# A change to a kernel

A Trainium2 kernel in raw Bass. Each change is traced through the code before it is run; then its result is given, and at the end why.

## The inputs

From the reference program:

~~~python
D_MODEL = 1024
BATCH = 1
SEQ = 512
DEPTH = 2
GRID_W = 64
CTX_LEN = 256
MIX_WIDTH = D_MODEL
RET_WIDTH = MIX_WIDTH // 2
RET_HEADS = 8
RET_HEAD_DIM = RET_WIDTH // RET_HEADS
FOURIER_WIDTH = MIX_WIDTH // 4
FOURIER_GROUPS = 4
CONV_WIDTH = MIX_WIDTH // 4
CONV_GROUPS = 4
CHUNK = 128
ROPE_BASE = 10000.0
FFN_HIDDEN = ((8 * D_MODEL // 3 + 127) // 128) * 128
EPS = 1e-6
Q0 = 0
K0 = Q0 + RET_WIDTH
V0 = K0 + RET_WIDTH
G0 = V0 + RET_WIDTH
F0 = G0 + RET_WIDTH
CB0 = F0 + FOURIER_WIDTH
CC0 = CB0 + CONV_WIDTH
CH0 = CC0 + CONV_WIDTH
IN_WIDTH = CH0 + CONV_WIDTH
kernel_name = 'hybrid_retention_fourier_shortconv_dit'
_drawn_inputs = setup_inputs
def setup_inputs(seed: int = 0) -> dict:
    key = jax.random.key(seed)
    ks = jax.random.split(key, 14)
    f32 = jnp.float32
    def nrm(k, shape, scale):
        return jax.random.normal(k, shape, f32) * scale
    base = np.log(2.0 ** (5.0 + np.arange(RET_HEADS)) - 1.0).astype(np.float32)
    return {
        'x': nrm(ks[0], (BATCH, SEQ, D_MODEL), 1.0),
        'c': nrm(ks[1], (BATCH, D_MODEL), 1.0),
        'ctx': nrm(ks[2], (BATCH, CTX_LEN, D_MODEL), 1.0),
        'c_ctx': nrm(ks[3], (D_MODEL,), 1.0),
        'w_mod': nrm(ks[4], (DEPTH, D_MODEL, 6 * D_MODEL), D_MODEL ** -0.5),
        'b_mod': nrm(ks[5], (DEPTH, 6 * D_MODEL), 0.02),
        'w_in': nrm(ks[6], (DEPTH, D_MODEL, IN_WIDTH), D_MODEL ** -0.5),
        'ret_decay_logit': jnp.asarray(base) + nrm(ks[7], (DEPTH, 2, RET_HEADS), 0.1),
        'mix_conv_w': nrm(ks[8], (DEPTH, 3, CONV_WIDTH), 3 ** -0.5),
        'w_out': nrm(ks[9], (DEPTH, MIX_WIDTH, D_MODEL), MIX_WIDTH ** -0.5),
        'ffn_w_up': nrm(ks[10], (DEPTH, D_MODEL, 2 * FFN_HIDDEN), D_MODEL ** -0.5),
        'ffn_conv_w': nrm(ks[11], (DEPTH, 3, 2 * FFN_HIDDEN), 3 ** -0.5),
        'ffn_w_down': nrm(ks[12], (DEPTH, FFN_HIDDEN, D_MODEL), FFN_HIDDEN ** -0.5),
        'final_norm_g': 1.0 + nrm(ks[13], (D_MODEL,), 0.05),
    }
def setup_inputs(seed=0):
    import zlib
    import numpy as np
    out = dict(_drawn_inputs(seed))
    spreads = {}
    factors = {}
    for name, (base, spread) in spreads.items():
        noise = np.random.default_rng([zlib.crc32(name.encode()), seed]).standard_normal(out[name].shape)
        drawn = base * np.exp(spread * noise) if base else spread * noise
        out[name] = __import__('jax').numpy.asarray(drawn.astype(out[name].dtype))
    for name, factor in factors.items():
        out[name] = (out[name] * factor).astype(out[name].dtype)
    return out
~~~

## The kernel

This version passes the check below. Parts that the changes do not touch are left out, as marked.

~~~python
import concourse.bass as bass
from concourse import mybir
from concourse.alu_op_type import AluOpType as ALU
import numpy as np
P = 128
T, C = 512, 256
TC = T + C
D = 1024
KB = D // P
DEPTH = 2
H, HD = 8, 64
HB = H * HD // P
# ... lines 13 to 63 left out
def split_ready(s, half):
    if type(s) is int and s == 0:
        return 2 + 4 * half
    if type(s) is int and s == 1:
        return 4 + 4 * half
    return 4 * s + 2 + 2 * half
# ... lines 70 to 109 left out
def front_highs(s, half):
    l = int(s >= PLAN[1, "kvq"])
    return 4 * l + 2 * (s - PLAN[l, "out"]) + half + 1
# ... lines 113 to 115 left out
MIXER_TAIL = 4
# ... lines 117 to 122 left out
def retention_plan(l):
    c0, c1 = NLC, NLC + 1
    items = [("state", (c0, None, 4), (c1, None, 4)), ("state", (c1, 4, 0), (c0, 4, 3))]
    if l == 0:
        items += [("chunk", c0, T, slice(HD, P), 4), ("chunk", c1, T + CH, slice(0, HD), 4)]
    pairs = [("state", (c, c, c + 1), (NLC - 1 - c, NLC - 1 - c, NLC - 2 - c)) for c in range(NLC - 1)]
    chunk = [("chunk", c, c * CH, slice(0, P), c) for c in range(NLC)]
# ... lines 130 to 138 left out
def mixer_plan(l):
# ... lines 140 to 160 left out
    half = MIXER_TAIL // 2
    return plan + tiles[used:used + half] + [("channels", 0), ("channels", 1)] + tiles[used + half:]
def build_program(nc, io):
# ... lines 164 to 175 left out
    raw = [new(f"raw{i}", [P, 8 * P]) for i in range(2)]
# ... lines 177 to 257 left out
    def vz(n, d):
        return vz_early[2 * n + d] if n < VALUES_EARLY else vz_late[d]
    V_ORDER = [0, 1, 4, 5, 2, 3]
    def key_bank(c):
        return aux((c + 2) % 4)
    def in_halves(p, ncol):
        return pair[p][:, :].rearrange("p (i c) -> p i c", i=2)[:, :, 0:HALF] if ncol == TC else pair[p][:, 0:ncol]
    def halves(ap, ncol):
        return ap.rearrange("p (i c) -> p i c", i=2) if ncol == TC else ap
    def pieces(a, b, ncol):
        if ncol < TC:
            return [(a, b, a)]
        cuts = [(a, min(b, HALF), a)] if a < HALF else []
        return cuts + ([(max(a, HALF), b, BANK + max(a, HALF) - HALF)] if b > HALF else [])
    def by_block(bank):
        return bank.rearrange("p (b i) -> p b i", b=HB)
    sem = nc.alloc_semaphore
    def vec(name, i):
        return vecs[:, vec_at[name] + i:vec_at[name] + i + 1]
    def vec_dyn(name, i):
        return vecs[:, bass.ds(i + vec_at[name], 1)]
    def mod(l, st, kind, b):
        i = mod_col(l, kind, b)
        return modv[:, st, i:i + 1]
    loaded = [sem(f"slab_loaded{i}") for i in range(2)]
    split = sem("slab_split")
    done = sem("slab_done")
    part_done, part_added = sem("first_part_done"), sem("first_part_added")
    half_done = [sem(f"half_slab_done{i}") for i in range(2)]
    drained = [sem(f"pair_drained{i}") for i in range(2)]
    c_loaded, c_ready = sem("c_loaded"), sem("c_ready")
    x_loaded = [sem(f"x_loaded{i}") for i in range(4)]
    consts_loaded = sem("consts_loaded")
    c_cols_loaded, first_loaded = sem("c_cols_loaded"), sem("first_consts_loaded")
    start_loaded = [sem(f"start_mods_loaded{i}") for i in range(8)]
    start_used, start_rows_ready = sem("start_weights_used"), sem("start_rows_ready")
    start_turned, start_ready = sem("start_mods_turned"), sem("start_mods_ready")
    mod_loaded = [sem(f"mod_loaded{i}") for i in range(2)]
    mod_used, mods_ready = sem("mod_used"), sem("mods_ready")
    fills = sem("fills_done")
    out_ready, out_stored = sem("out_ready"), sem("out_stored")
    rot_loaded = [sem(f"rot_loaded{i}") for i in range(2)]
    ld_ready = sem("ld_ready")
    dve_chain = sem("dve_chain")
    S = []
    for l in range(DEPTH):
        names = ["decay_exp", "decay_ready", "roped", "tr_done", "v_moved", "k_moved", "conv_done", "mid_ready", "vz_ready",
                 "u_done", "state_ready", "qxi_ready", "scores_done", "St_ready", "o_done", "o_copied", "osq_ready",
                 "hsum_done", "hrs_ready", "hrinv_ready", "hbc_done", "o_ready", "G_done", "G_hi_ready", "G_split",
                 "four_ready", "y_ready", "y_hi", "y_split", "tv_ready", "tg_ready", "silu_ready",
                 "p_ready", "hid_hi_ready", "hid_ready"] + (["x1_ctx", "x2_ctx"] if l == 0 else [])
        S.append({n: sem(f"{n}_{l}") for n in names})
    norms = {n: {k: sem(f"{k}_{n}") for k in ("sq_ready", "sq_added", "nt_ready", "hi_ready", "h_ready")
                 + (("sums_done", "rs_ready", "rinv_ready", "rbc_ready", "odd_sq_ready", "sq_summed")
                        if n == "n1_0" else ())}
# ... lines 313 to 318 stand in the diff
            norms[n][k] = shared
    def layer_cols(l):
        return [(0, 0, T), (1, T, TC)] if l == 0 else [(0, 0, T)]
    def drained_by(s):
        even = s - s % 2
        return drained[s % 2], pair_uses(even) + 1
    block = nc.Block()
    with block:
        @block.sync
        def _(sp):
            def load_slab(s, p):
                sp.dma_start(raw[p][:, :], io["slabs"][s, :, :]).then_inc(loaded[p], 16)
            def load_slabs(first, n):
                with sp.Fori(0, n) as i:
                    for p in range(2):
                        sp.wait_ge(split, 4 * (first + p - 1) + 8 * i)
                        load_slab(first + p + 2 * i, p)
            def load_mods(m, n):
                for j in range(m, m + n):
                    if j >= 2:
                        sp.wait_ge(mod_used, j - 1)
                    sp.dma_start(mod_slot[j % 2][:, :], io["mods"][j, :, :]).then_inc(mod_loaded[j % 2], 16)
            def load_x(j):
                sp.dma_start(x[:, 2 * j:2 * j + 2, :], io["x"][:, 2 * j:2 * j + 2, :]).then_inc(x_loaded[j], 16)
            def load_start(b):
                if b >= START_SLOTS:
                    sp.wait_ge(start_used, start_place(b) + 1)
                sp.dma_start(start_slot[start_place(b)][:, :, :], io["start_mods"][b, :, :, :])\
                    .then_inc(start_loaded[b], 16)
# ... lines 348 to 356 stand in the diff
            for dst, src in ((rope_cos[:, :], tab[:, 0:T]), (rope_sin[:, :], tab[:, T:2 * T]),
                             (expo[:, :, :].rearrange("p a b -> p (a b)"), tab[:, 2 * T:2 * T + 6 * CH]),
                             (chan[:, :], tab[:, 1792:2048])):
                sp.dma_start(dst, src).then_inc(consts_loaded, 16)
            m = 0
            for s in range(2, 3 * HB + 2):
                sp.wait_ge(split, split_ready(s - 2, 1))
                load_slab(s, s % 2)
                if s == 2:
                    for i, name in enumerate(("c", "c_ctx")):
                        sp.dma_start(c_b[:, i, :], io[name].to_broadcast([P, D])).then_inc(c_loaded, 16)
                load_mods(m, MODS_SLAB.get(s, 0))
                m += MODS_SLAB.get(s, 0)
            assert m == MODS_KVQ
            s = 3 * HB + 2
            load_slabs(s, (PLAN[0, "dft"] + NLF - s) // 2)
            for s in range(PLAN[0, "dft"] + NLF, PLAN[0, "out"] + 2):
                sp.wait_ge(split, 4 * (s - 1))
                if narrow(s):
                    sp.dma_start(raw[s % 2][:, 0:4 * P], io["slabs"][s, :, 0:4 * P]).then_inc(loaded[s % 2], 16)
                else:
                    load_slab(s, s % 2)
            sp.wait_ge(S[0]["o_ready"], NLC + NCC)
            load_mods(m, MODS_FIRST_OUT[0])
            m += MODS_FIRST_OUT[0]
            for i in range(KB // 2):
                for p in range(2):
                    s = PLAN[0, "out"] + 2 + 2 * i + p
                    sp.wait_ge(split, 4 * (s - 1))
                    load_slab(s, p)
                    if i + 1 < KB // 2:
                        load_mods(m, MODS_FIRST_OUT[i + 1] // 2)
                        m += MODS_FIRST_OUT[i + 1] // 2
            for s in range(PLAN[0, "up", 0] + 2, PLAN[1, "kvq"] + 2):
                sp.wait_ge(split, 4 * (s - 1))
                load_slab(s, s % 2)
                load_mods(m, MODS_AT.get(s - 2, 0))
                m += MODS_AT.get(s - 2, 0)
            def swap(src, slab, unit):
                p = unit % 2
                sp.wait_ge(*drained_by(slab))
                if unit >= 2:
                    sp.wait_ge(S[1]["roped"], unit - 1)
                for g in range(4):
                    a, b = 32 * g, 32 * (g ^ 1)
                    sp.dma_start(rot[p][a:a + 32, :], src[b:b + 32]).then_inc(rot_loaded[p], 16)
            kv, last = PLAN[1, "kvq"], q_slab(1, HB - 1) + 4
            units = {k_slab(1, j): (kT[:, j, 0:T], j) for j in range(HB)}
            units.update({q_slab(1, j): (Y[:, j, 0:T], HB + j) for j in range(HB)})
            for s in range(kv + 2, last):
                sp.wait_ge(split, 4 * (s - 1))
                load_slab(s, s % 2)
                if s in (kv + 3, kv + 5):
                    load_mods(m, MODS_LAST)
                    m += MODS_LAST
                if s - 3 in units:
                    swap(units[s - 3][0], s - 3, units[s - 3][1])
            assert MOD_START + m == n_mod
            s = last
            if s % 2:
                sp.wait_ge(split, 4 * (s - 1))
                load_slab(s, 1)
                s += 1
            load_slabs(s, (PLAN["end"] - s) // 2)
            for part, (_, a, b) in enumerate(norm_parts("final")):
                for k in range(0, KB, part + 1):
                    sp.wait_ge(out_ready, KB * part + k + 1)
                    sp.dma_start(io["out"][k, :, a:b], fin[:, k, a:b]).then_inc(out_stored, 16)
            sp.wait_ge(out_stored, 16 * 2 * KB)
        @block.gpsimd
        def _(pool):
            nc.gpsimd.memset(eps[:, :], EPS).then_inc(fills, 1)
            nc.gpsimd.memset(ones[:, :], 1.0).then_inc(fills, 1)
            pool.wait_ge(fills, 2)
            def split_half(s, half):
                if half and narrow(s):
# ... lines 433 to 439 stand in the diff
                elif n:
                    pool.wait_ge(done, s - 1)
                if out_front(s):
                    pool.wait_ge(front_high, front_highs(s, half))
                else:
                    nc.gpsimd.tensor_scalar(w_hi[p][:, a:b], raw[p][:, a:b], 1.0, 1.0, ALU.mult, ALU.mult).then_inc(split, 1)
                    pool.wait_ge(split, split_ready(s, half) - 1)
                nc.gpsimd.tensor_tensor(w_lo[p][:, a:b], raw[p][:, a:b], w_hi[p][:, a:b].bitcast(fp32),
                                        ALU.subtract).then_inc(split, 2 if out_front(s) else 3 if narrow(s) else 1)
            def lows(name):
                for part, (_, a, b) in enumerate(norm_parts(name)):
                    for k in POOL_LOWS[part]:
                        n = KB * part + k
                        pool.wait_ge(shifted, pool_lows_before(name, part, k) + 1)
                        nc.gpsimd.tensor_tensor(h_lo[:, k, a:b], nt_ring[n % NT][:, a:b], h_hi[:, k, a:b].bitcast(fp32),
                                                ALU.subtract).then_inc(pool_low, 1)
            behind = {PLAN[0, "up", 0] + 2: "n2_0", PLAN[1, "kvq"] + 2: "n1_1", PLAN[1, "up", 0] + 2: "n2_1"}
            for s in range(PLAN["end"]):
                if s in behind:
                    lows(behind[s])
                if s == 0:
                    for half in range(2):
                        for p in range(2):
                            split_half(p, half)
                elif s > 1:
                    for half in range(2):
                        split_half(s, half)
        @block.scalar
        def _(act):
            tab = io["tables"]
            act.dma_start(c_cols[:, :, :], io["c_cols"]).then_inc(c_cols_loaded, 16)
            for dst, src in ((vecs[:, :], io["vecs"]), (ident_small[:, :], tab[:, 2048:2048 + P + 172])):
                act.dma_start(dst, src).then_inc(first_loaded, 16)
            act.wait_ge(c_cols_loaded, 16)
            nc.scalar.activation(c_cols[:, :, :], c_cols[:, :, :], ACT.Silu).then_inc(c_ready, 1)
            act.wait_ge(fills, 2)
            def decays(l):
                s, o = S[l], l * 24
                if l:
                    act.wait_ge(S[0]["hid_ready"], NHB)
                act.wait_ge(consts_loaded, 16 * (4 + l))
                act.wait_ge(ld_ready, 3)
                for d, dst in ((0, mask), (1, eb)):
                    for hh in range(H):
                        nc.scalar.activation(dst[:, hh % 2, hh // 2, :], expo[:, 2 * d, :], ACT.Exp,
                                             scale=ld[:, o + 8 * d + hh:o + 8 * d + hh + 1]).then_inc(s["decay_exp"], 1)
                for d in range(2):
                    for b in range(HB):
                        q = o + 16 + 4 * d + b
                        nc.scalar.activation(xi[:, d, b, :], expo[:, 4 + d, :], ACT.Exp, scale=ld[:, q:q + 1])\
                            .then_inc(s["decay_exp"], 1)
                    nc.scalar.activation(zeta[:, d, :], ld[:, o + 8 * d:o + 8 * d + 8], ACT.Exp,
                                         scale=small[:, 2 + d:3 + d]).then_inc(s["decay_exp"], 1)
                for d in range(2):
                    r = slice(HD * d, HD * d + HD)
                    nc.scalar.activation(cdec[r, :], ld[r, o + 8 * d:o + 8 * d + 8], ACT.Exp, scale=float(CH))\
                        .then_inc(s["decay_exp"], 1)
            def move_start_rows(b):
                act.wait_ge(start_used, b + 1)
                if b >= 2:
                    act.wait_ge(start_turned, b - 1)
                nc.scalar.activation(start_rows[b % 2][:, :], aux(0)[:, 0:2 * P], ACT.Copy).then_inc(start_rows_ready, 1)
            def norm(name, ncol, l, sh, x_ready):
                s = norms[name]
                nc.scalar.activation(root_probe[:, :], eps[:, :], ACT.Sqrt)
                for k in range(0, KB, 2):
                    x_ready(k)
                    if k >= 4:
                        act.wait_ge(s["sq_summed"], k - 3)
                    nc.scalar.activation(sq_ring[k % 4][:, 0:ncol], x[:, k, 0:ncol], ACT.Square).then_inc(s["sq_ready"], 1)
                act.wait_ge(s["sums_done"], 1)
                w = group_tokens(0, ncol)
                nc.scalar.activation(both_roots[:, 0:w], aux(2)[:, 0:w], ACT.Sqrt, bias=eps[:, 0:1], scale=1.0 / D)\
                    .then_inc(s["rs_ready"], 1)
                move_start_rows(0)
                if sh is None:
                    return
                cols = [(0, 0, T)] + ([(1, T, TC)] if ncol == TC else [])
                for k in range(KB):
                    for st, a, b in cols:
                        act.wait_ge(s["nt_ready"], len(cols) * k + st + 1)
                        nc.scalar.activation(h_hi[:, k, a:b], nt[k % 2][:, a:b], ACT.Identity,
# ... lines 522 to 528 stand in the diff
                (_, _, mid), (_, _, ncol) = parts = norm_parts(name)
                def square(k, a, b):
                    if k >= 3:
                        act.wait_ge(s["sq_added"], k - 2)
                    nc.scalar.activation((sq[k % 2] if k else sq_sum)[:, a:b], x[:, k, a:b], ACT.Square)\
                        .then_inc(s["sq_ready"], 1)
                def root(part):
                    w = group_tokens(*parts[part][1:])
                    act.wait_ge(s["sums_done"], at_ + part + 1)
                    nc.scalar.activation(roots[:, part, 0:w], part_sum(part, slice(0, P), w), ACT.Sqrt,
                                         bias=eps[:, 0:1], scale=1.0 / D).then_inc(s["rs_ready"], 1)
                def high(part, k):
                    st, a, b = parts[part]
                    n = KB * part + k
                    act.wait_ge(s["nt_ready"], n + 1)
                    made = nt_ring[n % NT][:, a:b]
                    if k in POOL_LOWS[part]:
                        nc.scalar.activation(h_hi[:, k, a:b], made, ACT.Identity, bias=mod(l, st, sh, k))\
                            .then_inc(s["hi_ready"], 1)
                        nc.scalar.activation(made, made, ACT.Identity, bias=mod(l, st, sh, k)).then_inc(shifted, 1)
                        return
                    nc.scalar.activation(h_hi[:, k, a:b], made, ACT.Identity, bias=mod(l, st, sh, k))\
                        .then_inc(s["hi_ready"], 1)
                for k in range(KB - 2):
                    x_ready(k)
                    if k == 0:
                        nc.scalar.activation(root_probe[:, :], eps[:, :], ACT.Sqrt)
                    square(k, 0, ncol)
                for k in (KB - 2, KB - 1):
                    act.wait_ge(part_added, at_ + k - (KB - 3))
                    square(k, 0, mid)
                root(0)
                act.wait_ge(*drained_by(first + KB - 2))
                square(KB - 2, mid, ncol)
                if sh is not None:
                    high(0, 0)
                    high(0, 1)
                act.wait_ge(*drained_by(first + KB - 1))
                square(KB - 1, mid, ncol)
                if sh is None:
                    root(1)
                    return
                high(0, 2)
                high(0, 3)
                root(1)
                for part in range(2):
                    for k in range(4 * (1 - part), KB):
                        high(part, k)
            def x_after(first_slab, ctx):
                def ready(k):
                    act.wait_ge(*drained_by(first_slab + k))
                    if ctx is not None:
                        act.wait_ge(ctx[0], ctx[1] + k + 1)
                return ready
            for l in range(DEPTH):
# ... lines 584 to 630 left out
                for j in range(HB):
# ... lines 632 to 634 left out
                    elif j == 3:
# ... lines 636 to 639 left out
                def gate(j):
                    slab, p = PLAN[l, "g"] + j, j % 2
                    act.wait_ge(done, slab + 1)
                    if j >= 2:
                        act.wait_ge(s["y_ready"], j - 1)
                    nc.scalar.activation(halves(sg[p][:, 0:nlat], nlat), in_halves(p, nlat), ACT.Silu)\
                        .then_inc(drained[p], 1)
                n = 0
                for step in mixer_plan(l):
                    if step[0] == "tile":
                        _, phase, j, k = step
                        if k < KB - 1:
                            continue
                        slab = PLAN[l, phase] + j
                        if phase == "cch" and j % 2 == 0:
                            copy_out(slab, z[:, j // 2, 0:nlat], nlat)
                        elif phase == "cbf":
                            copy_out(slab, Y[:, (4 if j % 2 else 6) + j // 2, 0:nlat], nlat)
                        elif phase == "g" and j < 2:
                            act.wait_ge(s["conv_done"], FB)
                            gate(j)
                    elif step[0] == "out":
                        col = step[2]
                        act.wait_ge(s["o_done"], n + 1)
                        nc.scalar.activation(Y[:, 0:HB, col:col + CH], by_block(aux(2)), ACT.Copy)\
                            .then_inc(s["o_copied"], 1)
                        nc.scalar.activation(osq[:, :, :], by_block(aux(2)), ACT.Square).then_inc(s["osq_ready"], 1)
                    elif step[0] == "sums":
                        act.wait_ge(s["hsum_done"], n + 1)
                        nc.scalar.activation(roots[:, 0, :], aux(3)[:, 0:CH], ACT.Sqrt, bias=eps[:, 0:1], scale=1.0 / HD)\
                            .then_inc(s["hrs_ready"], 1)
                        n += 1
                if l == 0:
                    act.wait_ge(s["o_ready"], n)
                    for i, name in enumerate(("c", "c_ctx")):
                        act.dma_start(c_b[:, i, :], io[name].to_broadcast([P, D])).then_inc(c_loaded, 16)
                    act.dma_start(expo[:, :, :].rearrange("p a b -> p (a b)"), tab[:, 2 * T:2 * T + 6 * CH])\
                        .then_inc(consts_loaded, 16)
                def output_hi(k):
                    if k < HB:
                        act.wait_ge(s["y_ready"], k + 1)
                    elif k == 4:
                        act.wait_ge(s["four_ready"], FB * (2 if l == 0 else 1))
                    elif k == 6:
                        act.wait_ge(s["conv_done"], FB)
                        act.wait_ge(done, PLAN[l, "g"] + HB)
                    nc.scalar.activation(h_hi[:, k, 0:nlat], Y[:, k, 0:nlat], ACT.Copy).then_inc(s["y_hi"], 1)
                for n in range(dft_slabs(l)):
                    act.wait_ge(s["G_done"], n + 1)
                    nc.scalar.activation(G_hi[:, n, :], aux(n % 2), ACT.Copy).then_inc(s["G_hi_ready"], 1)
                    if n < 2:
                        gate(2 + n)
                    else:
                        output_hi(Y_ORDER[n - 2])
                def high_weights(s, half):
                    p, n = s % 2, s // 2
                    a, b = half * 4 * P, (half + 1) * 4 * P
                    if half == 0:
                        act.wait_ge(loaded[p], 16 * (n + 1))
                    if half == 0 and not narrow(s - 2):
                        act.wait_ge(half_done[p], n)
                    else:
                        act.wait_ge(done, s - 1)
                    nc.scalar.activation(w_hi[p][:, a:b], raw[p][:, a:b], ACT.Copy).then_inc(front_high, 1)
                for k in Y_ORDER[dft_slabs(l) - 2:]:
                    output_hi(k)
                    for p, half in HIGH_BEHIND.get(k, ()):
                        high_weights(PLAN[l, "out"] + p, half)
                if l == 0:
                    act.wait_ge(c_loaded, 64)
                    nc.scalar.activation(c_b[:, :, :], c_b[:, :, :], ACT.Silu).then_inc(c_ready, 1)
                norm_in_parts(f"n2_{l}", PLAN[l, "out"], SH2,
                              x_after(PLAN[l, "out"], (s["x1_ctx"], 0) if l == 0 else None))
                u = 0
                for g, n in enumerate(GROUPS):
                    s0 = PLAN[l, "up", g]
                    def hidden(i, first):
                        by_stream = l == 0 and first
                        def made(p):
                            return pair[p][:, 0:nlat] if by_stream else in_halves(p, nlat)
                        def kept(t):
                            return t[:, 0:nlat] if by_stream else halves(t[:, 0:nlat], nlat)
                        act.wait_ge(done, s0 + 1 + 2 * i)
                        if not first:
                            act.wait_ge(s["hid_ready"], u + i)
                        w = (l * 2 * NHB + u) * 3 + 1 + 3 * i
                        nc.scalar.activation(kept(tv), made(0), ACT.Copy, scale=vec_dyn("ffnw", w))\
                            .then_inc(s["tv_ready"], 1)
                        act.wait_ge(done, s0 + 2 + 2 * i)
                        nc.scalar.activation(kept(tg), made(1), ACT.Copy,
                                             scale=vec_dyn("ffnw", w + 3 * NHB)).then_inc(s["tg_ready"], 1)
                        act.wait_ge(drained[1], pair_uses(s0) + 1 + i)
                        nc.scalar.activation(tg[:, 0:nlat], tg[:, 0:nlat], ACT.Silu).then_inc(s["silu_ready"], 1)
                        act.wait_ge(s["p_ready"], u + 1 + i)
                        nc.scalar.activation(hid_hi[:, i, 0:nlat], tv[:, 0:nlat], ACT.Copy)\
                            .then_inc(s["hid_hi_ready"], 1)
                    hidden(0, u == 0)
                    with act.Fori(1, n) as i:
                        hidden(i, False)
                    u += n
            norm_in_parts("final", PLAN[1, "down", 2], None, x_after(PLAN[1, "down", 2], None))
            for k in range(1, KB, 2):
                act.wait_ge(out_ready, KB + k + 1)
                act.dma_start(io["out"][k, :, C:T], fin[:, k, C:T]).then_inc(out_stored, 16)
        @block.vector
        def _(dve):
            steps = [0]
            def chain(ins, base=None):
                steps[0] += 1
                ins.then_inc(dve_chain, 1)
                dve.wait_ge(dve_chain, steps[0] if base is None else base + steps[0])
            def mod_dots(j, slab, scratch=aux01):
                col = MOD_START + j
                if j:
                    dve.wait_ge(mod_used, j)
                for st in range(mod_streams(col)):
# ... lines 756 to 941 left out
            for l in range(DEPTH):
# ... lines 943 to 955 left out
                for j in range(HB):
# ... lines 957 to 969 left out
                    elif j == 1:
# ... lines 971 to 1005 left out
                def decayed(n):
                    for d, (_, prev, to) in enumerate(pairs[n][1:]):
                        r = slice(HD * d, HD * d + HD)
# ... lines 1009 to 1011 left out
                def decayed_queries(n):
                    _, _, col, rows, _ = chunks[n]
                    for d in query_directions(rows):
                        for hh in range(2):
                            to, r = slice(HD * d, HD * d + HD), slice(HD * hh, HD * hh + HD)
# ... lines 1017 to 1032 left out
                for at_, item in enumerate(plan):
# ... lines 1034 to 1051 left out
                    if item[0] == "state":
# ... lines 1053 to 1057 left out
                        else:
                            for d, (_, prev, to) in enumerate(item[1:]):
                                r = slice(HD * d, HD * d + HD)
# ... lines 1061 to 1065 left out
                        elif n_state < len(pairs):
# ... lines 1067 to 1086 left out
                    elif name == "sums":
                        dve.wait_ge(s["hrs_ready"], n_chunk + 1)
                        nc.vector.reciprocal(roots[:, 1, :], roots[:, 0, :]).then_inc(s["hrinv_ready"], 1)
                    elif name == "roots":
# ... lines 1091 to 1237 left out
        def _(pe):
# ... lines 1239 to 1252 left out
            def tile(p, s, n, order, hi, lo, cols, ready):
# ... lines 1254 to 1259 left out
                t = slice(n * P, n * P + P)
# ... lines 1261 to 1300 left out
            def start_mods(b):
                pe.wait_ge(start_loaded[b], 16)
                if b:
                    pe.wait_ge(start_rows_ready, b)
                for k in range(KB):
                    g = k % 4 * CG
                    ins = nc.tensor.matmul(aux(0)[g:g + CG, 0:2 * P], c_cols[:, k, :], start_slot[start_place(b)][:, k, :],
                                           start=k < 4, stop=k >= 4)
                ins.then_inc(start_used, 1)
            def keep_busy(n):
                for _ in range(n):
                    nc.tensor.matmul(pair[0][:, 0:2 * P], x[:, 0, 0:P], x[:, 1, 0:2 * P], start=True, stop=True)
            def turn_mods(b):
                pe.wait_ge(start_rows_ready, b + 1)
                if b:
                    pe.wait_ge(start_ready, 2 * b)
                for kind in range(2):
                    ins = nc.tensor.matmul(aux(1)[:, 4 * b + 2 * kind:4 * b + 2 * kind + 2],
                                           start_rows[b % 2][:, kind * P:kind * P + P], small[:, 6:8], start=True, stop=True)
                ins.then_inc(start_turned, 1)
            def slabs(first, n, *rest):
# ... lines 1322 to 1336 left out
            def part_tile(p, s, n, order, hi, lo, name, part, ready, halves_=(0, 1, 2)):
# ... lines 1338 to 1345 left out
                w = slice(n * P, n * P + P)
# ... lines 1347 to 1352 left out
                if part == 1 and 2 in halves_:
                    if n == 3:
                        ins.then_inc(half_done[p], 1)
                    elif n == len(order) - 1:
                        ins.then_inc(done, 1)
                return ins
            def part_sums(name, part):
                s = norms[name]
                _, a, b = norm_parts(name)[part]
                for i, (buf, wait) in enumerate(((sq_sum, (s["sq_added"], KB - 2 + part)),
# ... lines 1363 to 1365 left out
                    for g in range(P // CG):
                        ins = nc.tensor.matmul(part_sum(part, slice(g * CG, g * CG + CG), w),
# ... lines 1368 to 1375 left out
            def spread_by_rows(banks, rows, w):
                for g in range(P // CG):
                    r = slice(g * CG, g * CG + CG)
# ... lines 1379 to 1386 left out
            def slabs_into_norm(first, order, hi, lo, cols, ready, name, free, turns=None):
                rest = (order, hi, lo, cols, ready)
                first_pair(first, *rest, turns or last_late(len(order), 5 if name in NORMS[:2] else 4), turns is not None)
                slabs(first + 2, KB // 2 - 2, *rest)
# ... lines 1391 to 1404 left out
                        if p and n == ROOTS_AT:
                            part_roots(name, 0)
                        part_tile(p, s0 + p, n, *one, 1, None)
                if name == "final":
                    part_sums(name, 1)
                    part_roots(name, 1)
            def pair_behind_norm(first, name):
                s, uses = norms[name], pair_uses(first)
                one = (all_k, h_hi, h_lo, name)
                def ready(part, n):
                    return (s["hi_ready"], KB * part + n + 1), low_ready(norms, pool_low, name, part, n)
                turns = in_turns(KB, HIGH_LAG)
                for n in range(len(turns) + LOW_LAG):
                    if n < len(turns):
                        p, k = turns[n]
                        if k == 0:
                            begin(p, first + p, uses)
                        part_tile(p, first + p, k, *one, 0, ready, (0, 1))
                        if turns[n] == SUMS_BEHIND:
                            part_sums(name, 1)
                        if turns[n] == ROOTS_BEHIND:
                            part_roots(name, 1)
                    if n >= LOW_LAG:
                        p, k = turns[n - LOW_LAG]
                        part_tile(p, first + p, k, *one, 0, ready, (2,))
                for p in range(2):
                    lag = 0 if p else SECOND_LAG
                    for n in range(KB + lag):
                        if n < KB:
                            part_tile(p, first + p, n, *one, 1, ready, (0, 1))
                        if n >= lag:
                            part_tile(p, first + p, n - lag, *one, 1, ready, (2,))
            def spread_roots(name, part):
                s, at_ = norms[name], group_tokens(0, T) * part
                w = group_tokens(*layer_cols(0)[part][1:])
                pe.wait_ge(s["rinv_ready"], part + 1)
                spread(aux(2 + part), both_roots[:, at_:at_ + w], w).then_inc(s["rbc_ready"], 1)
            pe.wait_ge(fills, 2)
            all_k = list(range(KB))
            for l in range(DEPTH):
                s = S[l]
                both, lat = [(0, HALF), (HALF, TC)], [(0, T)]
                cols = both if l == 0 else lat
                n1, n2 = norms[f"n1_{l}"], norms[f"n2_{l}"]
                if l == 0:
                    pe.wait_ge(x_loaded[0], 16)
                    keep_busy(3)
                    for k in range(KB):
                        sum_squares("n1_0", k)
                        if k in (3, 5):
                            keep_busy(k // 2)
                    pe.wait_ge(c_ready, 1)
                    start_mods(0)
                    pe.wait_ge(first_loaded, 16 * 2)
                    spread_roots("n1_0", 0)
# ... lines 1460 to 1467 stand in the diff
                kv_rest = (all_k, h_hi, h_lo, both, parts_ready(n1["hi_ready"], n1["h_ready"], 2))
                if l == 0:
# ... lines 1470 to 1481 stand in the diff
                def values(j):
                    slab_ = v_slab(l, j)
                    pe.wait_ge(split, 4 * slab_ + 2)
                    if j == 0:
                        pe.wait_ge(*drained_by(k_slab(l, 1)))
                        pe.wait_ge(n1["nt_ready"], 2 * KB)
                    for half in range(2):
                        if half:
                            pe.wait_ge(split, 4 * slab_ + 4)
                        k, w = 2 * j + half, slice(half * 4 * P, (half + 1) * 4 * P)
                        for c in range(NLC + NCC):
                            t = slice(c * P, c * P + P)
                            for n, (xt, wt) in enumerate(((h_hi, w_hi), (h_hi, w_lo), (h_lo, w_hi))):
                                ins = nc.tensor.matmul(v_bank(c), xt[:, k, t], wt[1][:, w], start=k == 0 and n == 0,
                                                       stop=k == KB - 1 and n == 2)
                        ins.then_inc(done if half else half_done[1], 1)
                def turn_keys(c):
                    if c < 4:
                        pe.wait_ge(s["v_moved"], c + 2)
                    else:
                        pe.wait_ge(s["k_moved"], c - 3)
                    for b in range(HB):
                        ins = nc.tensor.transpose(key_bank(c)[:, b * P:b * P + P], kT[:, b, c * CH:c * CH + CH], ident[:, :])
                    ins.then_inc(s["tr_done"], 1)
                for n in range(2, 3 * HB):
                    if n in V_SLABS:
                        values(V_SLABS.index(n))
                        continue
                    p, sl = n % 2, k0 + n
                    uses = both if n in K_SLABS else cols
                    begin(p, sl, pair_uses(sl - p))
                    if n == Q_SLABS[2]:
                        pe.wait_ge(s["roped"], HB)
                    for k in range(KB):
                        tile(p, sl, k, all_k, h_hi, h_lo, uses, None)
                        if n == Q_SLABS[2] and k >= KB - KEYS_EARLY:
                            turn_keys(k - (KB - KEYS_EARLY))
                        elif n == Q_SLABS[3] and k < NLC + NCC - KEYS_EARLY:
                            turn_keys(KEYS_EARLY + k)
                n_state = n_chunk = n_queries = n_scores = 0
                def channels(n):
                    if n >= 2:
                        pe.wait_ge(s["G_split"], n - 1)
                    bank = aux(n % 2)
                    for b in range(FB):
                        if n < NLF:
                            even, odd = Y[:, 4 + b, n * P:n * P + P], ct[:, b * T // 2 + n * P:b * T // 2 + n * P + P]
                            nc.tensor.matmul(bank[:, 2 * b * P:(2 * b + 1) * P], even, chan[:, 0:P],
                                             start=True, stop=True)
                            ins = nc.tensor.matmul(bank[:, (2 * b + 1) * P:(2 * b + 2) * P], odd, chan[:, P:2 * P],
                                                   start=True, stop=True)
                        else:
                            col = T + (n - NLF) * P
                            ins = nc.tensor.matmul(bank[:, b * 2 * P:(b + 1) * 2 * P], Y[:, 4 + b, col:col + P],
# ... lines 1536 to 1542 left out
                for item in mixer_plan(l):
# ... lines 1544 to 1550 left out
                    if item[0] == "state":
                        if n_state == 0:
                            pe.wait_ge(s["k_moved"], NLC + NCC)
                        elif n_state > 1:
# ... lines 1555 to 1573 left out
                    if name == "scores":
# ... lines 1575 to 1581 left out
                        for b in range(HB):
                            for hh in range(2):
                                r = slice(HD * hh, HD * hh + HD)
# ... lines 1585 to 1587 left out
                    elif name == "out":
# ... lines 1589 to 1600 left out
                        for b in range(HB):
                            for hh in range(2):
                                r = slice(HD * hh, HD * hh + HD)
# ... lines 1604 to 1607 left out
                    elif name == "sums":
# ... lines 1609 to 1614 left out
                    else:
                        pe.wait_ge(s["hrinv_ready"], n_chunk + 1)
                        pe.wait_ge(s["St_ready"], 2 * n_scores)
                        for b in range(HB):
                            g = slice(b * CG, b * CG + CG)
# ... lines 1620 to 1625 left out
                for n in range(nd):
# ... lines 1627 to 1638 left out
                    for t in range(2):
                        if t and n < NLF:
                            pe.wait_ge(split, 4 * sl + 4)
                        for b in range(FB):
                            g = slice((2 * b + t) * P, (2 * b + t + 1) * P)
# ... lines 1644 to 1662 left out
                for g, n in enumerate(GROUPS):
# ... lines 1664 to 1666 left out
                    slabs(up + 2 * (g == 0), n - (g == 0), all_k, h_hi, h_lo, cols, None)
                    rest = (list(range(n)), hid_hi, hid_lo, cols,
                            lambda k: ((s["hid_hi_ready"], u + k + 1), (s["hid_ready"], u + k + 1)))
                    if g < len(GROUPS) - 1:
                        first_pair(down, *rest, last_late(n, 5 if l == 0 else 4))
                        slabs(down + 2, KB // 2 - 1, *rest)
# ... lines 1673 to 1675 left out
def tables():
# ... lines 1677 to 1698 left out
    row, half = np.arange(P)[:, None], np.arange(P)[None, :] // HD
    parts.append(row // HD == np.arange(CG)[None, :] // (CG // 2))
    parts.append((row % CG == half * (CG // 2)))
# ... lines 1702 to 1715 left out
def kernel(x, c, ctx, c_ctx, w_mod, b_mod, w_in, ret_decay_logit, mix_conv_w, w_out, ffn_w_up, ffn_conv_w,
# ... lines 1717 to 1719 left out
    slabs = []
    for l in range(DEPTH):
# ... lines 1722 to 1727 left out
        slabs.append(kvq)
        order = [b + j for j in range(FB) for b in (cc0, ch0)] + [b + j for j in range(FB) for b in (cb0, f0)]
        slabs.append(w[order + list(range(g0, g0 + HB))])
        slabs.append(token_tables(T)[:NLF])
        if l == 0:
            slabs.append(token_tables(C))
        slabs.append(tiles(np.asarray(w_out)[l].reshape(KB, P, D)[Y_ORDER].reshape(D, D), KB))
        up = tiles(np.asarray(ffn_w_up)[l], KB)
        b = 0
        for n in GROUPS:
            slabs.append(up[[k for j in range(b, b + n) for k in (j, NHB + j)]])
            slabs.append(tiles(np.asarray(ffn_w_down)[l][b * P:(b + n) * P], n))
            b += n
    slabs = np.concatenate(slabs)
# ... lines 1742 to 1760 left out
    arrays = {
# ... lines 1762 to 1764 left out
        "slabs": slabs, "start_mods": start, "mods": mods, "vecs": vecs, "tables": tables(),
# ... lines 1766 to 1768 left out
    io = {k[3:]: nc.dram_tensor(k, v.shape, mybir.dt.from_np(v.dtype), kind="ExternalInput").ap()
          for k, v in arrays.items()}
    io["out"] = nc.dram_tensor("out", (KB, P, T), mybir.dt.float32, kind="ExternalOutput").ap()
    build_program(nc, io)
# ... lines 1773 to 1775 left out
~~~

## The check

Each version is built for the chip and then run in the instruction-level simulator with its race detector on. The run must end, and the outputs must be finite and agree with the reference within bounds. A version can fail by a data race, a semaphore race, a deadlock, NaN or inf, wrong values, a read of memory that it has not written, or a refusal by the build. The simulator fills memory that was never written with NaN and refuses most reads of bytes that still belong to an earlier tile.

## Change 1, to the kernel above

~~~diff
--- before.py
+++ after.py
@@ -313,6 +313,7 @@
              for n in ["n1_0"] + NORMS}
     pool_low, shifted = sem("h_low_by_gpsimd"), sem("shift_added")
     front_high = sem("weights_high_by_scalar")
+    first_half = [sem(f"first_half_loaded{i}") for i in range(2)]
     for k in ("sums_done", "rs_ready", "rinv_ready", "rbc_ready"):
         shared = sem(f"{k}_parts")
         for n in NORMS:
@@ -348,9 +349,13 @@
             for j in range(KB // 2):
                 load_x(j)
             load_start(0)
-            load_slab(0, 0)
+            def load_first_halves(half):
+                w = slice(half * 4 * P, (half + 1) * 4 * P)
+                for p in range(2):
+                    sp.dma_start(raw[p][:, w], io["slabs"][p, :, w]).then_inc(loaded[p] if half else first_half[p], 16)
+            load_first_halves(0)
             load_start(1)
-            load_slab(1, 1)
+            load_first_halves(1)
             for b in range(2, KB):
                 load_start(b)
             tab = io["tables"]
@@ -433,7 +438,9 @@
                     return
                 p, n = s % 2, s // 2
                 a, b = (0, 4 * P) if half == 0 else (4 * P, slab_blocks(s) * P)
-                if half == 0:
+                if n == 0 and half == 0:
+                    pool.wait_ge(first_half[p], 16)
+                elif n == 0 or half == 0:
                     pool.wait_ge(loaded[p], 16 * (n + 1))
                 if n and half == 0 and not narrow(s - 2):
                     pool.wait_ge(half_done[p], n)
@@ -522,7 +529,10 @@
                                              bias=mod(l, st, sh, k)).then_inc(s["hi_ready"], 1)
                     if k == 0:
                         move_start_rows(1)
-                    if k + 2 < KB:
+                    elif k == 1:
+                        move_start_rows(2)
+                        move_start_rows(3)
+                    elif k + 2 < KB:
                         move_start_rows(k + 2)
             def norm_in_parts(name, first, sh, x_ready):
                 s, l, at_ = norms[name], 0 if name == "n2_0" else 1, 2 * NORMS.index(name)
@@ -1460,8 +1470,6 @@
                     turn_mods(0)
                     spread_roots("n1_0", 1)
                     start_mods(1)
-                    keep_busy(1)
-                    turn_mods(1)
                 def parts_ready(hi_sem, lo_sem, per):
                     return lambda n: ((hi_sem, per * (n + 1)), (lo_sem, per * (n + 1)))
                 k0 = PLAN[l, "kvq"]
@@ -1470,12 +1478,16 @@
                     begin(0, 0, None)
                     for k in range(KB):
                         tile(0, 0, k, *kv_rest)
-                        if k + 2 < KB:
+                        if k < 2:
+                            turn_mods(k + 1)
+                        if 0 < k < KB - 2:
                             start_mods(k + 2)
                         if k == 0:
                             begin(1, 1, None)
                         tile(1, 1, k, *kv_rest)
-                        if k + 2 < KB:
+                        if k == 0:
+                            start_mods(2)
+                        elif k + 2 < KB:
                             turn_mods(k + 2)
                 else:
                     pair_behind_norm(k0, "n1_1")
~~~

### Trace

1. Hunks, in order.
   - New semaphores `first_half[0..1]`.
   - SP replaces `load_slab(0, 0)` and `load_slab(1, 1)` by four half loads into `raw[p][:, 0:512]` and `raw[p][:, 512:1024]`.
   - The pool wait in `split_half` now depends on the half when n == 0.
   - ACT `norm` moves `move_start_rows(2)` from trip 0 to trip 1.
   - PE drops `keep_busy(1)` and the early `turn_mods(1)`.
   - In the first pair, PE reorders `start_mods` and `turn_mods`. This touches aux(0), aux(1), `start_rows`, `start_used`, `start_rows_ready`, `start_turned` and `start_ready`.

2. Semaphore supply. The printed allocations are about 72 for the layers, 31 for the norms, 4 shared, and some 45 others, roughly 152. Two more stay below the 256 on the core, of which some are reserved.

3. Half loads. `w` is 0:512 for half 0 and 512:1024 for half 1, and `raw` has 8 * P = 1024 columns. The halves are disjoint and together cover the slab. Each is a 128-partition copy with contiguous rows on both sides, legal for an SP DMA. `load_first_halves(0)` raises `first_half[0]` and `first_half[1]` to 16. `load_first_halves(1)` raises `loaded[0]` and `loaded[1]` to 16. None of these semaphores has two DMAs in flight. That matters because DMAs sharing a semaphore can fill each other's count, as the Trainium skill's DMA page states.

4. Do the later `loaded` counts still hold? Slab 2 raises `loaded[0]` from 16 to 32, and pool waits 16 * (1 + 1) = 32 for it. Nothing shifts.

5. Pool reads. The order is (s0,h0), (s1,h0), (s0,h1), (s1,h1).
   - h0: n == 0 and half == 0, so the wait is `first_half[p]` at 16, and columns 0:512 are read.
   - h1: `elif n == 0 or half == 0` waits `loaded[p]` at 16, which covers 512:1024.
   
   The second-half wait is needed because `first_half` says nothing of the second half. Both waits are present. For n > 0 and half 1 there is no wait on `loaded`, but half 0 of the same slab waited for the whole load on the same queue.

6. Overwrite of `raw[0]` by slab 2. SP waits `split_ready(0, 1)` = 2 + 4 = 6. `split` reaches 2 after (s0,h0), 4 after (s1,h0), 6 after (s0,h1). Both reads of `raw[0]` are complete by then. Slab 3 waits 8, after (s1,h1). Sound.

7. ACT moves. Trip 0 does move 1. Trip 1 enters the elif and does 2 and 3. Trips 2 to 5 do 4 to 7, and trips 6 and 7 do nothing. With move 0 before the loop, all eight run once and in order, so `start_rows_ready` still counts b + 1.

8. PE order.
   - Before the pair: start 0, turn 0, start 1.
   - Trip 0: tile(0,0,0), turn 1, begin(1), tile(1,1,0), start 2.
   - Trip 1: tile(0,0,1), turn 2, start 3, tile(1,1,1), turn 3.
   - Trip 2: tile, start 4, tile, turn 4.
   - Trip 5: start 7, turn 7.
   - Trips 6 and 7: neither.
   
   Every index 0 to 7 is started and turned once, in order.

9. Buffers. `start_mods(b)` overwrites aux(0) after `start_rows_ready` >= b, so move b-1 has read it. Move b writes `start_rows[b % 2]` after `start_turned` >= b - 1, so turn b-2 has read it. Move 2 needs turned 1, and move 3 needs turned 2, i.e. turn 1. `turn_mods(b)` shares bank aux(1) with the DVE reader and waits `start_ready` >= 2 * b, so the earlier read is done before the PE write. A bank collision is closed by that line.

10. Can ACT and PE wait on each other?
    - Turn 1 needs rows_ready 2, from move 1 after hi(0). Move 1 needs start_used 2, from start 1, already issued before the pair.
    - Start 2 needs rows_ready 2, which move 1 gives.
    - hi(1) needs `nt_ready` of k = 1; turn 1 has been issued after tile(0,0,0).
    - Turn 2 needs rows_ready 3, from move 2. Move 2 follows hi(1) and needs start_used 3, from start 2 at the end of trip 0.
    - Start 3 needs rows_ready 3. Move 3 needs start_used 4, from start 3, and turned 2.
    - hi(2) follows move 3. Turn 2 precedes start 3 on PE, so block 2's modulation can be available.
    - Turn 3 needs rows_ready 4: move 3. From trip 2 the former pattern returns.
    
    Left where it was, move 2 would sit before hi(1) and wait for start 2. The relocation on ACT fits the relocation on PE.

11. Is there a cycle through DVE? tile(0,0,0) takes `parts_ready(..., 2)`: hi_ready 2 and h_ready 2, the low part of k = 0. Turn 1 now comes after it. If DVE waited for turn 1 (to scale nt of k = 1) before producing the low of k = 0, PE would never reach turn 1. The same holds for k = 1: tile(0,0,1) needs h_ready 4, and turn 2 follows. Formerly turn 1 preceded tile 0 and turn 2 preceded tile(0,0,1), so such a one-block lead was permitted. The DVE loop is in the left-out lines 756 to 941, so its order cannot be read. If lows follow their own block before the next modulation wait, the chain completes. The double buffer `nt[k % 2]` allows either order. This stays open.

12. Removed `keep_busy(1)`. It wrote pair[0] scratch and carried no increment. The tile's first matmuls come after `begin(0, 0, None)`; the start flag inside `tile` is in left-out lines, though the remaining earlier `keep_busy` writes to pair[0] pose the same demand. No wait goes with the block.

13. SP progress. `load_start(b)` waits on `start_used` for a reused slot. `start_place` is unseen, but start 2 now depends only on tiles 0 of slabs 0 and 1, whose weights were queued earlier on SP. Pool's half-0 splits need only `first_half`, and the second halves were also issued before any `start_used` wait. No cycle is visible.

14. Weighing. The load split, counts, slot reuse and ACT/PE handshakes all close. The riskiest new access is the pool read of `raw[p][:, 0:512]`, closed by `pool.wait_ge(first_half[p], 16)`. The remaining exposure is a deadlock through the unseen DVE order of step 11. The printed lines show no cycle, and the matching moves on both engines point to a consistent schedule. The forecast is a pass, with deadlock the main alternative.

Verdict before the run: it passes the check (chance of passing: 68 in 100).

### Result

The version passed the check. It also gave the right result on a Trainium2 chip.

## Why change 1 passed

A near version failed with a semaphore race:

~~~text
SemaphoreRace: Pool (I-660) waits for semaphore $100 slab_loaded0 >= 16, which can be met by SP (I-131) (incremented it to 16) and also by SP (I-134) (incremented it to 32): on hardware the wait may pass after either.
~~~

From that version to this one:

~~~diff
--- before.py
+++ after.py
@@ -314,4 +314,5 @@
     pool_low, shifted = sem("h_low_by_gpsimd"), sem("shift_added")
     front_high = sem("weights_high_by_scalar")
+    first_half = [sem(f"first_half_loaded{i}") for i in range(2)]
     for k in ("sums_done", "rs_ready", "rinv_ready", "rbc_ready"):
         shared = sem(f"{k}_parts")
@@ -352,5 +353,5 @@
                 w = slice(half * 4 * P, (half + 1) * 4 * P)
                 for p in range(2):
-                    sp.dma_start(raw[p][:, w], io["slabs"][p, :, w]).then_inc(loaded[p], 16)
+                    sp.dma_start(raw[p][:, w], io["slabs"][p, :, w]).then_inc(loaded[p] if half else first_half[p], 16)
             load_first_halves(0)
             load_start(1)
@@ -438,8 +439,8 @@
                 p, n = s % 2, s // 2
                 a, b = (0, 4 * P) if half == 0 else (4 * P, slab_blocks(s) * P)
-                if n == 0:
-                    pool.wait_ge(loaded[p], 16 * (half + 1))
-                elif half == 0:
-                    pool.wait_ge(loaded[p], 16 * (n + 2))
+                if n == 0 and half == 0:
+                    pool.wait_ge(first_half[p], 16)
+                elif n == 0 or half == 0:
+                    pool.wait_ge(loaded[p], 16 * (n + 1))
                 if n and half == 0 and not narrow(s - 2):
                     pool.wait_ge(half_done[p], n)
@@ -705,5 +706,5 @@
                     a, b = half * 4 * P, (half + 1) * 4 * P
                     if half == 0:
-                        act.wait_ge(loaded[p], 16 * (n + 2))
+                        act.wait_ge(loaded[p], 16 * (n + 1))
                     if half == 0 and not narrow(s - 2):
                         act.wait_ge(half_done[p], n)
~~~

The easiest place to break is the split load of slabs 0 and 1. SP issues `load_first_halves(0)` and `load_first_halves(1)` with only `load_start(1)` between them, so both halves of `raw[p]` can be in flight together. The pool engine reads columns 0:512 first. What keeps that read right is `.then_inc(loaded[p] if half else first_half[p], 16)` together with `pool.wait_ge(first_half[p], 16)`. The 16 on each semaphore has one producing DMA. The second half waits on `loaded[p]` at 16, and slab 2 can raise `loaded[0]` to 32 only after `split` reaches 6, when both reads of `raw[0]` are over.

The near version raised `loaded[p]` for both halves and waited `16 * (half + 1)`. Its message names Pool I-660 waiting for `slab_loaded0 >= 16`, met by SP I-131 (to 16) or SP I-134 (to 32). These are likely the two half loads of slab 0.

The deciding rule, that a wait must not be satisfiable by different unordered increments, comes from the message. The Trainium skill's page "DMA: Bandwidth & Descriptors" gives the chip reason: up to 16 engines finish independently, so a second DMA's early completions can fill the first one's count. Stale weights from the near version on a chip: not run.

The trace in hindsight. The forecast was right. Steps 3 to 6 decided it: separate semaphores for the halves, a wait on each, and `split` at 6 before slab 2 overwrites `raw[0]`. Those steps recount correctly, as does the total of 152 semaphores.

Step 13 is false in "start 2 now depends only on tiles 0 of slabs 0 and 1". `start_mods(2)` also waits `start_loaded[2]` at 16 and `start_rows_ready` at 2, and PE reaches it after `turn_mods(1)`, which waits `start_ready` at 2. Its claim that second halves were issued before any `start_used` wait is a guess: `load_start(1)` comes first, and `START_SLOTS` is not printed.

Step 11 left the DVE order open, and step 12 leaned on unseen lines of `tile`. The passing run settles step 11: no deadlock arises.

To carry over. When one load is split into two DMAs that can be in flight together and a reader waits for the first alone, check that each part has its own semaphore, that each reader waits on the one for its part, and that later counts on the old semaphore still match.
